# A change to a kernel

A Trainium2 kernel in raw Bass. Each change is traced through the code before it is run; then its result is given, and at the end why.

## The inputs

From the reference program:

~~~python
D_MODEL = 1024
BATCH = 1
SEQ = 1024
DEPTH = 2
GRID_W = 64
Q_BLOCK = 128
HEAD_DIM = 64
EPS = 1e-6
ROPE_THETA = 10000.0
A_HEADS = 8
A_KV_HEADS = 2
A_GROUPS = A_HEADS // A_KV_HEADS
A_Q = A_HEADS * HEAD_DIM
A_KV = A_KV_HEADS * HEAD_DIM
A_OUT = A_Q
B_HEADS = 8
B_NOPE = 64
B_ROPE = 32
B_V = 64
B_Q_LORA = 256
B_KV_LORA = 128
B_OUT = B_HEADS * B_V
C_HEADS = 16
C_KV_HEADS = 4
C_GROUPS = C_HEADS // C_KV_HEADS
C_Q = C_HEADS * HEAD_DIM
C_KV = C_KV_HEADS * HEAD_DIM
WINDOW = 128
EVEN_IN = A_Q + 2 * A_KV + A_OUT + B_Q_LORA + B_KV_LORA + B_ROPE + B_OUT
EVEN_MIX = A_OUT + B_OUT
ODD_IN = C_Q + 2 * C_KV + C_Q
ODD_MIX = C_Q
N_EVEN = (DEPTH + 1) // 2
N_ODD = DEPTH // 2
DEPTH_2 = 1
CHUNK = 64
D_MIX = D_MODEL
D_LRU = D_MIX // 2
LRU_BLOCKS = 8
LRU_BLOCK = D_LRU // LRU_BLOCKS
CONV_WIDTH = 4
LRU_C = 8.0
GLA_HEADS = 4
GLA_DV = (D_MIX - D_LRU) // GLA_HEADS
GLA_DK = GLA_DV // 2
GLA_K = GLA_HEADS * GLA_DK
GLA_V = GLA_HEADS * GLA_DV
GATE_RANK = 16
GATE_TAU = 16.0
def setup_inputs(seed=0):
    out = dict(first_inputs(seed))
    for name, value in second_inputs(seed + 1).items():
        if name != "x":
            out[name + "_2"] = value
    return out
def setup_inputs(seed=0):
    import zlib
    import numpy as np
    out = dict(_drawn_inputs(seed))
    spreads = {}
    factors = {'norm_w': 8.0,
     'a_q_norm': 8.0,
     'a_k_norm': 8.0,
     'b_q_lora_norm': 8.0,
     'b_kv_lora_norm': 8.0,
     'c_sink': 8.0,
     'norm1_2': 2.899,
     'lru_ba_2': 36.326,
     'lru_bi_2': 32.542,
     'gla_b_alpha_2': 8.0,
     'gla_norm_2': 6.818,
     'norm2_2': 4.29,
     'final_norm_2': 7.767,
     'conv_b_2': 3.217}
    for name, (base, spread) in spreads.items():
        noise = np.random.default_rng([zlib.crc32(name.encode()), seed]).standard_normal(out[name].shape)
        drawn = base * np.exp(spread * noise) if base else spread * noise
        out[name] = __import__('jax').numpy.asarray(drawn.astype(out[name].dtype))
    for name, factor in factors.items():
        out[name] = (out[name] * factor).astype(out[name].dtype)
    return out
~~~

## The kernel

This version passes the check below. Parts that the changes do not touch are left out, as marked.

~~~python
from contextlib import ExitStack
import numpy as np
import concourse.bass as bass
from concourse import mybir
F32 = mybir.dt.float32
F32R = mybir.dt.float32r
ALU = mybir.AluOpType
ACT = mybir.ActivationFunctionType
AX_X = mybir.AxisListType.X
P = 128
SEQ = 1024
DM = 1024
TT = SEQ // P
DT = DM // P
HALF = 512
HD = 64
# ... lines 17 to 22 left out
C_HEADS, C_KV = 16, 4
# ... lines 24 to 29 left out
WIN = 3 * P
E_Q, E_K, E_V, E_GA, E_CQ, E_CKV, E_KR, E_GB = 0, 512, 640, 768, 1280, 1536, 1664, 1696
O_Q, O_K, O_V, O_G = 0, 1024, 1280, 1536
S_LX, S_LG, S_Q, S_K, S_V, S_G, S_Z = 0, 512, 1024, 1280, 1536, 2048, 2560
def shape_constants():
# ... lines 35 to 47 left out
    at = angles(tok, B_ROPE)
    ang_b = np.tile(np.concatenate([at, at]), (4, 1))
    rel = np.arange(WIN)[None, :] - P - np.arange(P)[:, None]
    away = np.where(np.abs(rel) <= P, -np.abs(rel), -1e30).astype(f)
    slopes = (2.0 ** (-8.0 * np.arange(1, C_HEADS + 1, dtype=f) / C_HEADS)).astype(f)
    slopes = np.tile(slopes[None, :], (P, 1))
# ... lines 54 to 56 left out
    at, where = 0, {}
# ... lines 58 to 61 left out
class Signal:
    def __init__(self, sem, known):
        self.sem, self.known, self.n, self.values = sem, known, 0, {}
    def up(self, *key, by=1):
        self.n += by
        self.values[key] = self.n
        return self.sem, by
    def landed(self, *key):
        return self.up(*key, by=16)
    def at(self, *key):
        return self.sem, (1 if self.known is None else self.known[key])
    def all_so_far(self):
        return self.sem, self.n
    def steps(self, *names):
        return [Step(self, name) for name in names]
# ... lines 77 to 79 left out
    def up(self, *key):
        return self.chain.up(self.name, *key)
    def at(self, *key):
        return self.chain.at(self.name, *key)
def rows(i, n=P):
    return slice(i * n, (i + 1) * n)
def halves(h):
    return slice(h * HALF, (h + 1) * HALF)
def build(nc, d, where, known):
    pe, act, dve, pool, sp = nc.tensor, nc.scalar, nc.vector, nc.gpsimd, nc.sync
    ctx = ExitStack()
    signals = {}
    def signal(name):
        signals[name] = Signal(ctx.enter_context(nc.semaphore(name)), known[name] if known else None)
        return signals[name]
    BASE = 16512
    def place(name, kb, shape, dt=F32):
        return nc.alloc_sbuf_tensor_at(name, shape, dt, offset=BASE + int(kb * 1024))
    def const(name):
        a, n = where[name]
        return d["consts"][:, a:a + n]
    ps = ctx.enter_context(nc.psum_tensor("ps", [P, 8, HALF], F32))
    def pair(b, r=slice(0, P)):
        return ps[r, b:b + 2, :].rearrange("p b n -> p (b n)")
    MOD = place("MOD", 0, [P, 48])
    COLA = place("COLA", 0.25, [P, P])
    COLB = place("COLB", 0.75, [P, 48])
    GS = place("GS", 1.0, [P, 2, DT])
# ... lines 108 to 118 left out
    IDENT = place("IDENT", 2.0625, [P, P])
    SM = place("SM", 2.5625, [P, 2, 3, TT])
    SLOPE = place("SLOPE", 2.75, [P, C_HEADS])
    SINK = place("SINK", 2.8125, [P, C_HEADS])
    NSINK = place("NSINK", 2.875, [P, C_HEADS])
    X = place("X", 3, [P, DT, SEQ])
    SQX = place("SQX", 35, [P, 3, SEQ])
    MIX = place("MIX", 79.5, [P, DT, SEQ])
    T1 = place("T1", 111.5, [P, 2, SEQ])
# ... lines 128 to 130 left out
    HH = place("HH", 143.5, [P, DT, SEQ], F32R)
    HL = place("HL", 175.5, [P, DT, SEQ], F32R)
# ... lines 133 to 135 left out
    FIRST = Stage(X, SQX, HH, HL)
# ... lines 137 to 142 left out
    def tile(*args, **more):
        tiles.append(Tile(*args, **more))
        return len(tiles) - 1
    def cols(w, c0, m=P):
        v = w.rearrange("(k p) n -> p k n", p=P)
        return lambda dst: [(dst, v[:, :, c0:c0 + m])]
# ... lines 149 to 156 left out
    w_high, w_low, w_used = signal("w_high"), signal("w_low"), signal("w_used")
    ev_act, ev_dve = signal("ev_act"), signal("ev_dve")
    def evicted(t):
        return (ev_act if tiles[t].gone == "act" else ev_dve).at(t)
    def sp_weights(t):
        if t >= 2:
            sp.wait_ge(*w_low.at(t - 2))
        raw, _, _ = places(t)
        for dst, src in tiles[t].pieces(raw):
            sp.dma_start(dst, src).then_inc(*w_loaded[t % 2].landed(t))
    def act_high(t):
        raw, high, _ = places(t)
        user = t - 2
        while user >= 0 and tiles[user].own:
            user -= 2
        act.wait_ge(*w_loaded[t % 2].at(t))
        if user >= 0:
            act.wait_ge(*w_used.at(user))
        act.activation(high[:, :, :], raw[:, :, :], ACT.Copy).then_inc(*w_high.up(t))
    def pool_low(t):
        raw, high, low = places(t)
        pool.wait_ge(*w_high.at(t))
        pool.tensor_tensor(low[:, :, :], raw[:, :, :], high[:, :, :].bitcast(F32), ALU.subtract).then_inc(*w_low.up(t))
    def pe_feature(t, k, high, low):
        s, w = t % 2, tiles[t]
        _, wh, wl = places(t)
# ... lines 183 to 194 left out
    def pe_tile(t, high, low, made=None, beside=None):
        for k in range(tiles[t].kt):
            if made:
                pe.wait_ge(*made(k))
            pe_feature(t, k, high, low)
            if beside:
                beside(k)
    def pe_two_tiles(first, second, high, low, made):
        for k in range(DT - 2):
            pe.wait_ge(*made(k))
            pe_feature(first, k, high, low)
            pe_feature(second, k, high, low)
        for t in (first, second):
            for k in range(DT - 2, DT):
                pe.wait_ge(*made(k))
                pe_feature(t, k, high, low)
    def act_evict(t, dst, func=ACT.Copy, scale=1.0):
        act.wait_ge(*w_used.at(t))
        act.activation(dst, pair(2 * (t % 2), slice(0, tiles[t].out)), func, scale=scale).then_inc(*ev_act.up(t))
    even_in, odd_in, second_in = d["even_w_in"][0], d["odd_w_in"][0], d["w_in_2"][0]
# ... lines 215 to 222 left out
    def nope(i):
        def pieces(dst):
            v = dst.rearrange("p k (h e) -> p k h e", h=2)
            return [(v[:, k, :, :], uq[:, k, 2 * i:2 * i + 2, 0:B_NOPE]) for k in range(2)]
        return pieces
    def ropes(i):
        def pieces(dst):
            v = dst.rearrange("p k (h e) -> p k h e", h=4)
            return [(v[:, k, :, :], uq[:, k, 4 * i:4 * i + 4, B_NOPE:]) for k in range(2)]
        return pieces
    B_PARTS = [("n", 0), ("k", 0), ("r", 0), ("r", 1), ("n", 1), ("k", 1), ("n", 2), ("k", 2), ("n", 3), ("k", 3)]
    uk = d["b_w_uk"][0].rearrange("c h e -> c (h e)")
    B_PROJ = [tile(cols(uk, i * P), kt=1) if part == "k" else tile((nope if part == "n" else ropes)(i), kt=2)
              for part, i in B_PARTS]
    EVEN_FIRST, ODD_FIRST = own_places("EVEN_FIRST", 111.5, 115.5, 63), own_places("ODD_FIRST", 35, 39, 47)
# ... lines 238 to 245 stand in the diff
    S_KEY = [tile(cols(second_in, S_K + i * P)) for i in range(2)]
    S_VAL = [tile(cols(second_in, S_V + i * P)) for i in range(4)]
    S_QRY = [tile(cols(second_in, S_Q + i * P)) for i in range(2)]
    S_GATES = [tile(cols(second_in, c0 + i * P)) for c0 in (S_LG, S_G) for i in range(4)]
    S_OUT = [tile(cols(d["w_out_2"][0], i * P), gone="dve") for i in range(8)]
    def act_two_tiles(first):
        act_high(first)
        act_high(first + 1)
# ... lines 254 to 256 left out
    def act_square(n, f, buffer=None, gain=1.0, made=sq_made, summed=sq_summed, at=FIRST):
# ... lines 258 to 260 left out
        act.activation(buffer[:, f % 2, :], at.x[:, f, :], ACT.Square, scale=gain).then_inc(*made.up(n, f))
    def act_last_square(n, h, buffer=None, gain=1.0, made=sq_made, summed=sq_summed, at=FIRST):
        buffer, f = buffer or at.sq, DT - 1
        act.wait_ge(*summed.at(n, f - 2))
        act.activation(buffer[:, f % 2, halves(h)], at.x[:, f, halves(h)], ACT.Square, scale=gain).then_inc(*made.up(n, f, h))
    def dve_add_last_square(n, h, buffer=SQX, made=sq_made, summed=sq_summed):
# ... lines 267 to 269 left out
        dve.tensor_tensor(buffer[:, 2, halves(h)], buffer[:, 2, halves(h)], buffer[:, f % 2, halves(h)], ALU.add).then_inc(
# ... lines 271 to 278 left out
        for _ in range(n):
            pe.matmul(ps[:, bank, 0:P], IDENT[:, :], IDENT[:, :], start=True, stop=True)
    def pe_token_sums(n, bank, buffer=SQX, summed=sq_summed, by_halves=True):
# ... lines 282 to 295 left out
    def dve_spread(n, rc, at=FIRST, spot=None):
        spot = at.sq[:, 0, :] if spot is None else spot
        dve.wait_ge(*rc_made.at(n))
        for h in range(2):
            dve.tensor_copy(spot[:, halves(h)].rearrange("p (t n) -> p t n", t=4),
                            rc[:, 4 * h:4 * h + 4].unsqueeze(2).to_broadcast([P, 4, P])).then_inc(*spread_made.up(n, h))
    def pe_spread(n, at=FIRST, spot=None, bank=6):
        spot = at.sq[:, 0, :] if spot is None else spot
        for t in range(TT):
            if t % 4 == 0:
                pe.wait_ge(*spread_made.at(n, t // 4))
# ... lines 307 to 318 stand in the diff
                p = f - 1
# ... lines 320 to 332 stand in the diff
            act.activation(HH[:, f, :], mix(f), ACT.Copy).then_inc(*m_high.up(n, f))
    def dve_split_mix(n, mix):
        for f in range(DT):
            dve.wait_ge(*m_high.at(n, f))
            dve.tensor_tensor(HL[:, f, :], mix(f), HH[:, f, :].bitcast(F32), ALU.subtract).then_inc(*m_low.up(n, f))
    def dve_last_residual(t, gate=None, at=FIRST):
        f = DT - 1
        dve.wait_ge(*w_used.at(t))
        for h in range(2):
            dve.scalar_tensor_tensor(at.x[:, f, halves(h)], ps[:, 2 * (t % 2) + h, :], gate[:, f:f + 1] if gate is not None else 1.0,
                                     at.x[:, f, halves(h)], ALU.mult, ALU.add).then_inc(*(ev_dve.up(t) if h else ev_dve.up(t, 0)))
    def dve_residual(t, f, gate=None, at=FIRST):
        dve.wait_ge(*w_used.at(t))
        dve.scalar_tensor_tensor(at.x[:, f, :], pair(2 * (t % 2)), gate[:, f:f + 1] if gate is not None else 1.0, at.x[:, f, :],
                                 ALU.mult, ALU.add).then_inc(*ev_dve.up(t))
    def act_out_tiles(ts, n, more=None, at=FIRST):
# ... lines 349 to 377 left out
        for name, src, n in of:
# ... lines 379 to 393 left out
    x_turned, x_copied, x_spilled, x_back = signal("x_turned"), signal("x_copied"), signal("x_spilled"), signal("x_back")
# ... lines 395 to 439 left out
        for i, (dst, src) in enumerate(packs):
# ... lines 441 to 541 left out
    def act_modulate():
        act.wait_ge(*mod_made.at(0, "gain"))
        for f in range(DT):
            if f % 2 == 0:
# ... lines 546 to 548 left out
                act.activation(T1[:, 0, :], XN[:, f, :], ACT.Identity, bias=MOD[:, f:f + 1],
                               scale=GS[:, 0, f:f + 1]).then_inc(*act_scaled.up(f))
# ... lines 551 to 563 left out
    CQH, CQL = place("CQH", 35, [P, 2, SEQ], F32R), place("CQL", 15, [P, 2, SEQ], F32R)
    CKH, CKL = place("CKH", 23, [P, 1, SEQ], F32R), place("CKL", 27, [P, 1, SEQ], F32R)
# ... lines 566 to 582 left out
    def sp_swap(r, src, dst, parts, width=16):
# ... lines 584 to 615 left out
    def act_rope_copy(t, r, gain, rows_=slice(0, P), square=True, G=None):
# ... lines 617 to 643 left out
    def dve_rope_add(r, dst, cos, sin, rows_=slice(0, P)):
# ... lines 645 to 664 left out
    def pe_even_proj():
        def beside(j, k):
# ... lines 667 to 773 left out
        for j, (hi, lo, gain) in enumerate(((CQH[:, 0, :], CQL[:, 0, :], col["q_lora"][:, 0:1]),
                                            (CQH[:, 1, :], CQL[:, 1, :], col["q_lora"][:, 1:2]),
                                            (CKH[:, 0, :], CKL[:, 0, :], col["kv_lora"][:, 0:1]))):
# ... lines 777 to 858 left out
    QN, KN, QR = place("QN", 143.5, [P, 4, SEQ]), place("KN", 159.5, [P, 4, SEQ]), place("QR", 175.5, [P, 2, SEQ])
# ... lines 860 to 880 left out
    def act_query(D, h, piece):
# ... lines 882 to 888 left out
        else:
            src, at = QR[rows(h % 4, 32), h // 4, :], rope_parts_of(h)[piece - 3]
# ... lines 891 to 896 left out
    def rest_query(eng, D, h, piece):
# ... lines 898 to 907 left out
        else:
            src, parts = QR[rows(h % 4, 32), h // 4, :], rope_parts_of(h)
# ... lines 910 to 1006 left out
    def act_dense(D, beside=None):
# ... lines 1008 to 1043 left out
    def pool_dense(D, beside=None):
# ... lines 1045 to 1095 left out
    def act_attention_a():
        def beside(s):
# ... lines 1098 to 1108 left out
    def pool_attention_a():
        pool.wait_ge(*va_copied.at())
        pool.wait_ge(*w_used.at(EVEN_PROJ[-1]))
        def beside(s):
# ... lines 1113 to 1145 left out
    def pe_b_proj():
        pe.wait_ge(*e_done.at("A", N - 1))
        pe.wait_ge(*uv_low.at())
        for i, t in enumerate(B_PROJ):
            high, low = (CKH, CKL) if B_PARTS[i][0] == "k" else (CQH, CQL)
# ... lines 1151 to 1185 left out
    def dve_b_proj():
        for r in range(2):
            g, dst = BG[:, (r + 1) % 2, :], QR[:, r, :]
# ... lines 1189 to 1198 left out
    def act_attention_b():
        def beside(s):
# ... lines 1201 to 1208 left out
    def pool_attention_b():
        pool.wait_ge(*vb_copied.at(TT - 1))
        pool.wait_ge(*w_used.at(B_PROJ[-1]))
        def beside(s):
# ... lines 1213 to 1240 left out
    def pool_even_out():
        pool_in_turn()
        for t in EVEN_OUT[1:]:
            pool_low(t)
    def dve_even_out():
# ... lines 1246 to 1249 left out
        for f, t in enumerate(EVEN_OUT[:-1]):
            dve_residual(t, f, MOD[:, 16:24])
            dve_add_square(1, f)
        dve_last_residual(EVEN_OUT[-1], MOD[:, 16:24])
# ... lines 1254 to 1257 left out
        dve_spread(1, RC)
    QC, KC = place("QC", 3, [P, DT, SEQ]), place("KC", 35, [P, 2, SEQ])
# ... lines 1260 to 1334 stand in the diff
        dve.wait_ge(*soft.at("two"))
        dve.reciprocal(SP8[:, 3, :], SP8[:, 2, :]).then_inc(*soft.up("over"))
        dve.wait_ge(*soft.at("over"))
        dve.tensor_tensor(SP8[:, 4, :], SP8[:, 1, :], SP8[:, 3, :], ALU.mult).then_inc(*soft.up("z"))
        dve.wait_ge(*soft.at("z"))
        dve.tensor_tensor(SP8[:, 5, :], SP8[:, 4, :], SP8[:, 4, :], ALU.mult).then_inc(*soft.up("zz"))
        dve.memset(SP8[:, 6, :], 1.0 / (2 * terms + 1)).then_inc(*soft.up("sum", terms))
        dve.wait_ge(*soft.at("zz"))
        for k in range(terms - 1, -1, -1):
            dve.wait_ge(*soft.at("sum", k + 1))
            dve.tensor_tensor(SP8[:, 6, :], SP8[:, 6, :], SP8[:, 5, :], ALU.mult).then_inc(*soft.up("times", k))
            dve.wait_ge(*soft.at("times", k))
            dve.tensor_scalar(SP8[:, 6, :], SP8[:, 6, :], 1.0 / (2 * k + 1), None, ALU.add).then_inc(*soft.up("sum", k))
        dve.wait_ge(*soft.at("sum", 0))
        dve.tensor_tensor(SP8[:, 6, :], SP8[:, 6, :], SP8[:, 4, :], ALU.mult).then_inc(*soft.up("atanh"))
        dve.tensor_scalar(SP8[:, 7, :], lam, -1.0, 0.0, ALU.mult, ALU.max).then_inc(*soft.up("max"))
        dve.wait_ge(*soft.at("max"))
        dve.scalar_tensor_tensor(SP8[:, 7, :], SP8[:, 6, :], 2.0, SP8[:, 7, :], ALU.mult, ALU.add).then_inc(*soft.up("plus"))
# ... lines 1353 to 1361 stand in the diff
            dve.wait_ge(*c_key_high.at(0, r))
            dve.tensor_tensor(C_KL[0][rows(r, HD), :], KC[0:HD, 0, :], C_KH[0:HD, 0, :].bitcast(F32),
                              ALU.subtract).then_inc(*c_key_low0.up(0, r))
        for t in range(2):
            dve.wait_ge(*c_query_high.at(t))
            dve.tensor_tensor(C_QL[:, t, :], QC[:, t, :], C_QH[t][:, :].bitcast(F32), ALU.subtract).then_inc(
                *c_query_low0.up(t))
    NG = C_KV * TT
    NU = 2 * NG
    C_KH, C_QL = place("C_KH", 59, [P, C_KV, SEQ], F32R), place("C_QL", 3, [P, DT, SEQ], F32R)
    C_KL = [place(f"C_KL{i}", kb, [P, SEQ], F32R) for i, kb in enumerate((107.5, 149.75, 153.75, 157.75))]
    C_QH = [place(f"C_QH{i}", kb, [P, SEQ], F32R) for i, kb in enumerate((51, 55, 161.75, 165.75))]
    C_VS = place("C_VS", 169.75, [P, 2, TT, P], F32R)
    C_PTH, C_PTL = place("C_PTH", 177.75, [P, 2, 3, 4, P], F32R), place("C_PTL", 189.75, [P, 2, 3, 4, P], F32R)
    C_SB, C_PR = place("C_SB", 143.5, [P, 4, WIN + 1]), place("C_PR", 133.5, [P, 4, WIN + 1])
    C_OT, C_O2 = place("C_OT", 139.53125, [P, HALF]), [place("C_O20", 141.53125, [P, 2 * P]), place("C_O21", 117.75, [P, 2 * P])]
    AWAY, C_RID, C_G = place("AWAY", 75, [P, WIN]), place("C_RID", 76.5, [P, 2 * P]), place("C_G", 77.5, [P, 2, 2 * P])
    BF = [place("BF0", 111.5, [P, 4, WIN]), place("BF1", 127.5, [P, 4, WIN])]
    C_RS, C_RI, C_NM = (place(n, 117.5 + 0.03125 * i, [P, 2, 4]) for i, n in enumerate(("C_RS", "C_RI", "C_NM")))
    c_tables = signal("c_tables")
# ... lines 1382 to 1384 left out
    c_raised, c_high, c_moved, c_key_high, c_query_high, c_sink = signal("c_act").steps(
        "raised", "high", "moved", "key_high", "query_high", "sink")
    c_pool = signal("c_pool")
    c_mixed, c_wide, c_bias, c_v_high, c_values, c_key_low, c_query_low = c_pool.steps(
# ... lines 1389 to 1398 left out
    def pe_c_scores(u):
        g, p = u // 2, u % 2
        i, n = g // TT, g % TT
        lo, hi, _ = window(n)
# ... lines 1403 to 1407 left out
        high, low = C_QH[t % 4], C_QL[:, t, :]
# ... lines 1409 to 1416 left out
    def pe_c_turn(u):
        p = u % 2
        lo, hi, _ = window(u // 2 % TT)
# ... lines 1420 to 1427 left out
    def pe_c_spread(g):
# ... lines 1429 to 1431 left out
        for t in range(2):
            last = pe.transpose(ps[:, 7, rows(t)], C_RID[:, rows(t)], IDENT[:, :])
        last.then_inc(*c_spread.up(g))
    def pe_c_values(g):
        i, n = g // TT, g % TT
        lo, hi, _ = window(n)
# ... lines 1438 to 1442 left out
        for k in range(hi - lo):
            for m, pt in enumerate((C_PTH, C_PTL)):
                last = pe.matmul(ps[:, 6, :], C_VS[:, i % 2, lo + k, :], pt[:, g % 2, k, :, :].rearrange("p h n -> p (h n)"),
# ... lines 1446 to 1458 stand in the diff
                pe_c_spread((u - 3) // 2)
            if u % 2 == 0 and 4 <= u:
                pe_c_values((u - 4) // 2)
    def dve_c_bias(u, j):
        g, hd = u // 2, 2 * (u % 2) + j
# ... lines 1464 to 1469 left out
        if n == 0:
            dve.wait_ge(*c_bias.at(i, hd))
# ... lines 1472 to 1474 left out
    def of_pair(u, pt):
        lo, hi, _ = window(u // 2 % TT)
# ... lines 1477 to 1479 left out
    def dve_c_low(u):
        low, turned = of_pair(u, C_PTL)
        high, _ = of_pair(u, C_PTH)
        dve.wait_ge(*c_high.at(u))
        dve.tensor_tensor(low, turned, high.bitcast(F32), ALU.subtract).then_inc(*c_low.up(u))
# ... lines 1485 to 1487 left out
            dve.wait_ge(*c_wide.at(g - 2))
        dve.reciprocal(C_RI[:, g % 2, :], C_RS[:, g % 2, :]).then_inc(*c_inverse.up(g))
# ... lines 1490 to 1495 stand in the diff
                          ps[:, 7, 0:2 * P].rearrange("p (t n) -> p t n", t=2), mix_pair(i, n),
                          ALU.mult).then_inc(*c_gated.up(g))
    def dve_c_add(g):
# ... lines 1499 to 1501 left out
        for e in range(2):
            high, low = (x.rearrange("p (t e n) -> p e t n", t=2, e=2)[:, e]
                         for x in (ps[0:HD, 6, :], C_OT[0:HD, :]))
            last = dve.tensor_tensor(C_O2[g % 2][rows(e, HD), :].rearrange("p (t n) -> p t n", t=2), high, low, ALU.add)
        last.then_inc(*c_added.up(g))
    def dve_attention_c():
        dve.wait_ge(*c_sinks.at())
        for u in range(NU + 6):
# ... lines 1510 to 1517 left out
                dve_c_gate((u - 4) // 2)
            if u % 2 == 1 and 5 <= u < NU + 5:
# ... lines 1520 to 1532 stand in the diff
        if i:
            act.wait_ge(*c_raised.at(16 * i - 1, 1))
        act.activation(C_SB[:, :, WIN:WIN + 1], NSINK[:, 4 * i:4 * i + 4].unsqueeze(2), ACT.Copy).then_inc(*c_sink.up(i))
    def act_c_raise(u, j):
        g, hd = u // 2, 2 * (u % 2) + j
        lo, hi, _ = window(g % TT)
        c0 = WIN - (hi - lo) * P
# ... lines 1540 to 1542 left out
        act.activation(C_PR[:, hd, c0:WIN + 1], C_SB[:, hd, c0:WIN + 1], ACT.Exp, bias=C_NM[:, g % 2, hd:hd + 1], scale=-1.0,
                       accum_out=C_RS[:, g % 2, hd:hd + 1]).then_inc(*c_raised.up(u, j))
    def act_c_high(u):
        high, turned = of_pair(u, C_PTH)
        act.wait_ge(*c_turned.at(u))
        if u >= 4:
            act.wait_ge(*c_summed.at(u // 2 - 2))
        act.activation(high, turned, ACT.Copy).then_inc(*c_high.up(u))
    def act_c_move(g):
# ... lines 1552 to 1558 stand in the diff
                act.wait_ge(*c_sink.at(u // 16))
            if u < NU:
# ... lines 1561 to 1567 left out
            if i < C_KV:
                if u % 16 == 5:
                    act_c_keys(i)
                elif u % 16 in (7, 9):
                    act_c_query(2 * i + (u % 16 - 7) // 2)
# ... lines 1573 to 1583 left out
    def pool_c_bias(i, hd):
        if i >= 2:
            pool.wait_ge(*c_biased.at(16 * (i - 1) - 1, 1))
        c_pool_in_turn()
        pool.tensor_scalar(BF[i % 2][:, hd, :], AWAY[:, :], SLOPE[:, 4 * i + hd:4 * i + hd + 1], None, ALU.mult).then_inc(
            *c_bias.up(i, hd))
    def pool_c_keys(i):
        base = (i % 2) * HD
        for r in range(2):
            pool.wait_ge(*c_key_high.at(i, 1))
            c_pool_in_turn()
            pool.tensor_tensor(C_KL[i][rows(r, HD), :], KC[base:base + HD, i // 2, :],
                               C_KH[base:base + HD, i, :].bitcast(F32), ALU.subtract).then_inc(*c_key_low.up(i, r))
    def pool_c_query(t):
        pool.wait_ge(*c_query_high.at(t))
        c_pool_in_turn()
        pool.tensor_tensor(C_QL[:, t, :], QC[:, t, :], C_QH[t % 4][:, :].bitcast(F32), ALU.subtract).then_inc(
            *c_query_low.up(t))
    def pool_c_wide(g):
# ... lines 1603 to 1606 left out
        pool.tensor_copy(C_RID[:, :].rearrange("p (h n) -> p h n", h=4),
                         C_RI[:, g % 2, :].unsqueeze(2).to_broadcast([P, 4, HD])).then_inc(*c_wide.up(g))
    def pool_c_mix(g):
        i, n = g // TT, g % TT
        mix = mix_pair(i, n)
        pool.wait_ge(*c_added.at(g))
        c_pool_in_turn()
# ... lines 1614 to 1620 stand in the diff
            if u % 2 == 0 and 2 <= u <= NU:
                pool_c_wide((u - 2) // 2)
# ... lines 1623 to 1625 left out
            if i < C_KV:
                if u % 16 in (1, 2, 3, 4):
                    pool_c_bias(i, u % 16 - 1)
# ... lines 1629 to 1634 left out
            elif u % 16 == 6 and u < NU:
                c_pool_in_turn()
                pool_low(ODD_OUT[0])
                pool.wait_ge(*w_low.at(ODD_OUT[0]))
# ... lines 1639 to 1642 left out
    def sp_odd_out():
        sp.wait_ge(*c_values.at(C_KV - 1))
# ... lines 1645 to 1664 left out
    def act_odd_out():
        act.wait_ge(*c_mixed.at(NG - 1))
        act_split_mix(1, mix_of)
        def gained(f, h=None):
            gain = col["final_norm"][:, f:f + 1]
# ... lines 1670 to 1820 left out
    def pe_second_proj():
        def beside(j, k):
# ... lines 1823 to 2036 left out
        dve_normalize(2, GAINS, None, turned="gained")
# ... lines 2038 to 2094 left out
        act_out_tiles(S_OUT, 3, more, at=LAST)
# ... lines 2096 to 2111 left out
        dve_last_residual(t, at=LAST)
# ... lines 2113 to 2117 left out
    NPAIR, NPROD, RING, HK, NPLAIN = D_FF // P, 7, 6, DT // 2, 2
# ... lines 2119 to 2122 left out
    WSR = place("WSR", 95, [P, RING, HK, P])
# ... lines 2124 to 2198 left out
        src = WSR[:, q % RING, :, :] if is_sum(j, o) else w_block(*plain_block(j, o))
# ... lines 2200 to 2334 left out
        for i, dst in enumerate({M3: (CG[:, N2], CU[:, N2]), M5: (CG[:, N1],), M2: (CU[:, N1],)}[o]):
# ... lines 2336 to 2428 left out
    def dve_add(j, name, after, dst, a, b, op=ALU.add, copied=None, waits=()):
# ... lines 2430 to 2435 left out
    def dve_after(j, o):
        bank = [ps[:, b, :] for b in range(4)]
# ... lines 2438 to 2637 left out
_INS = ["x", "c", "norm_w", "ada_w", "ada_b", "even_w_in", "a_q_norm", "a_k_norm", "b_q_lora_norm", "b_kv_lora_norm",
        "b_w_uq", "b_w_uk", "b_w_uv", "even_w_out", "odd_w_in", "c_sink", "odd_w_out", "final_norm", "norm1_2",
# ... lines 2640 to 2642 left out
def kernel(**inputs):
# ... lines 2644 to 2648 left out
    def program(known):
        nc = bacc.Bacc("TRN2", target_bir_lowering=False, num_devices=1)
# ... lines 2651 to 2656 stand in the diff
    r = run_bass_kernel_spmd(nc, [{f"in_{name}": a for name, a in arrays.items()}], core_ids=[0])
    return r.results[0]["out_x"]
~~~

## The check

Each version is built for the chip and then run in the instruction-level simulator with its race detector on. The run must end, and the outputs must be finite and agree with the reference within bounds. A version can fail by a data race, a semaphore race, a deadlock, NaN or inf, wrong values, a read of memory that it has not written, or a refusal by the build. The simulator fills memory that was never written with NaN and refuses most reads of bytes that still belong to an earlier tile. The race detector takes semaphore waits and drains, with what follows from them, as order. Queue order serves between TensorE's matmuls and transposes, except in the row-tile case below; on another engine it does not order a compute instruction's write after an earlier compute instruction's read, whatever the distance. It also counts as data races, when nothing orders them, two engines on one PSUM bank and 32-partition quadrant, reads included; two matmuls from different row tiles of one tiling mode into one bank and quadrant; and two Pool instructions in which different Q7 cores both read or both write the same 16 partitions, the cores being counted from each operand's start partition. A wait on an engine's compute instruction covers its earlier compute instructions. Most reads of SBUF or PSUM bytes last written under another tensor's name are refused, padding included.

## Change 1, to the kernel above

~~~diff
--- before.py
+++ after.py
@@ -238,8 +238,6 @@
     EVEN_OUT = [tile(cols(d["even_w_out"][0], i * P), gone="dve", own=None if i else EVEN_FIRST) for i in range(8)]
     KEYS_FIRST, LRU_FIRST = own_places("KEYS_FIRST", 59, 63, 67), own_places("LRU_FIRST", 67.25, 71.25, 75.25)
     ODD_KV = [tile(cols(odd_in, O_K + i * P), own=None if i else KEYS_FIRST) for i in range(4)]
-    ODD_Q = [tile(cols(odd_in, O_Q + i * P)) for i in range(8)]
-    ODD_GATES = [tile(cols(odd_in, O_G + i * P)) for i in range(8)]
     ODD_OUT = [tile(cols(d["odd_w_out"][0], i * P), gone="dve", own=None if i else ODD_FIRST) for i in range(8)]
     S_LRU = [tile(cols(second_in, S_LX + i * P), own=None if i else LRU_FIRST) for i in range(4)]
     S_Z16 = tile(cols(second_in, S_Z, 16), m=16, stacked=True)
@@ -307,12 +305,14 @@
             last = pe.transpose(pair(bank)[:, rows(t)], spot[:, rows(t)], IDENT[:, :])
         last.then_inc(*spread_turned.up(n))
     n_scaled, n_high, n_low = signal("n_scaled"), signal("n_high"), signal("n_low")
-    def dve_normalize(n, gain, shift, turned=None, at=FIRST):
+    def dve_normalize(n, gain, shift, turned=None, at=FIRST, plain=None):
         dve.wait_ge(*spread_turned.at(turned or n))
         for f in range(DT + 1):
             if f < DT:
                 if f >= 2:
                     dve.wait_ge(*n_low.at(n, f - 2))
+                    if plain:
+                        dve.wait_ge(*plain.at(f - 2))
                 dve.scalar_tensor_tensor(T1[:, f % 2, :], at.x[:, f, :], gain[:, f:f + 1], pair(6), ALU.mult,
                                          ALU.mult).then_inc(*n_scaled.up(n, f))
             if f:
@@ -320,13 +320,15 @@
                 dve.wait_ge(*n_high.at(n, p))
                 dve.scalar_tensor_tensor(at.low[:, p, :], T1[:, p % 2, :], shift[:, p:p + 1] if shift is not None else 0.0,
                                          at.high[:, p, :].bitcast(F32), ALU.add, ALU.subtract).then_inc(*n_low.up(n, p))
-    def act_normalize(n, shift, beside={}, at=FIRST):
+    def act_normalize(n, shift, beside={}, at=FIRST, plain=None):
         for f in range(DT):
             if f in beside:
                 beside[f]()
             act.wait_ge(*n_scaled.at(n, f))
             act.activation(at.high[:, f, :], T1[:, f % 2, :], ACT.Identity,
                            bias=shift[:, f:f + 1] if shift is not None else 0.0).then_inc(*n_high.up(n, f))
+            if plain:
+                plain(f)
     m_high, m_low = signal("m_high"), signal("m_low")
     def act_split_mix(n, mix):
         for f in range(DT):
@@ -1260,75 +1262,279 @@
     VC, VFC = place("VC", 43, [P, TT, C_KV * HD]), place("VFC", 51, [P, 2, SEQ])
     vc_turned, vc_copied = signal("vc_turned"), signal("vc_copied")
     soft = signal("soft")
-    ODD_PROJ = ODD_KV + ODD_Q + ODD_GATES
     GATE67 = place("GATE67", 103.5, [P, 26, SEQ])
     def mix_of(f):
         return GATE67[:, 25 * (f - 6), :] if f >= 6 else MIX[:, f, :]
     def mix_pair(i, n):
         return GATE67[:, 0:26:25, rows(n)] if i == C_KV - 1 else MIX[:, 2 * i:2 * i + 2, rows(n)]
+    NB, ORING, K1, K2, T_1, T_2 = 8, 4, slice(0, DT // 2), slice(DT // 2, DT), halves(0), halves(1)
+    ONE, TWO, THREE, FOUR, FIVE, SIX, SEVEN = range(1, 8)
+    O_ORDER = [(THREE, FIVE, TWO, SIX, FOUR, SEVEN, ONE)] * (NB - 1) + [(SEVEN, ONE, THREE, FIVE, TWO, SIX, FOUR)]
+    O_STEPS = [(j, o) for j in range(NB) for o in O_ORDER[j]]
+    O_SUMS = {FIVE: ((0, 0), (0, 1), ALU.add), TWO: ((1, 0), (1, 1), ALU.add), ONE: ((0, 0), (1, 1), ALU.add),
+              SEVEN: ((0, 1), (1, 1), ALU.subtract), SIX: ((1, 0), (0, 0), ALU.subtract)}
+    O_PLAIN = {THREE: (0, 0), FOUR: (1, 1)}
+    O_SHARES = {ONE: ((0, 0, 1), (1, 1, 1)), TWO: ((1, 0, 1), (1, 1, -1)), THREE: ((0, 1, 1), (1, 1, 1)),
+                FOUR: ((0, 0, 1), (1, 0, 1)), FIVE: ((0, 1, 1), (0, 0, -1)), SIX: ((1, 1, 1),), SEVEN: ((0, 0, 1),)}
+    EARLY, LATE = ODD_KV[2] % 2, ODD_KV[3] % 2
+    O_RAW = place("O_RAW", 79.5, [P, DT, SEQ])
+    O_HIGH = place("O_HIGH", 79.5, [P, DT, SEQ], F32R)
+    O_S3, O_S3R = place("O_S3", 59, [P, 2, DT // 2, HALF], F32R), place("O_S3R", 67, [P, DT // 2, HALF])
+    O_W = [[place("O_W00", 111.5, [P, DT, P]), place("O_W01", 115.5, [P, DT, P])],
+           [place("O_W10", 127.5 + 4 * LATE, [P, DT, P]), place("O_W11", 135.5 + 4 * LATE, [P, DT, P])]]
+    O_SLOT = (119.5, 123.5, 127.5 + 4 * EARLY, 135.5 + 4 * EARLY)
+    O_WH = [place(f"O_WH{i}", kb, [P, DT // 2, P], F32R) for i, kb in enumerate(O_SLOT)]
+    O_WL = [place(f"O_WL{i}", kb + 2, [P, DT // 2, P], F32R) for i, kb in enumerate(O_SLOT)]
+    O_WS = [place(f"O_WS{i}", kb + 2, [P, DT // 2, P]) for i, kb in enumerate(O_SLOT)]
+    GST = place("GST", 51, [P, 2, SEQ])
+    O_RSUM = {THREE: O_S3R[:, :, :], SIX: O_RAW[:, K1, T_2], FOUR: O_RAW[:, K2, T_1], ONE: O_RAW[:, K2, T_2], SEVEN: O_RAW[:, K1, T_1]}
+    O_X = {THREE: (O_S3[:, 0], O_S3[:, 1]), FIVE: (HH[:, K2, T_2], HL[:, K2, T_2]), TWO: (HH[:, K1, T_1], HL[:, K1, T_1]),
+           SIX: (HH[:, K1, T_2], HL[:, K1, T_2]), FOUR: (HH[:, K2, T_1], HL[:, K2, T_1]),
+           SEVEN: (O_HIGH[:, K1, T_2], O_HIGH[:, K1, T_1]), ONE: (O_HIGH[:, K2, T_1], O_HIGH[:, K2, T_2])}
+    ow_in, od_used = [signal("od_w_in0"), signal("od_w_in1")], signal("od_used")
+    od_wsum, od_wlow = signal("od_pool").steps("wsum", "wlow")
+    od_raw, od_high, od_whigh, od_copied, gate_made = signal("od_act").steps("raw", "high", "whigh", "copied", "gate")
+    od_sum, od_low, od_added = signal("od_dve").steps("sum", "low", "added")
+    gates_out = [signal("gates_out0"), signal("gates_out1")]
+    gates_in = [signal(f"gates_in{i}") for i in range(C_KV)]
+    def od_step(j, o):
+        return O_STEPS.index((j, o))
+    def od_end(j):
+        return len(O_ORDER[j]) * (j + 1) - 1
+    def od_sharers(j, g, n):
+        return [o for o in O_ORDER[j] if any(share[:2] == (g, n) for share in O_SHARES[o])]
+    def od_moved(j, o, g, n):
+        return (od_copied if od_sharers(j, g, n)[0] == o else od_added).at(j, o, g, n)
+    def od_whole(j, g, n):
+        return od_moved(j, od_sharers(j, g, n)[-1], g, n)
+    def od_out(j, g, n):
+        return GST[:, g, halves(n)] if j < C_KV else QC[:, 2 * (j - C_KV) + g, halves(n)]
+    def od_block(j, g, c):
+        return O_W[j % 2][g][:, (K1, K2)[c], :]
+    def sp_odd_pair(j):
+        if j >= 2:
+            sp.wait_ge(*od_wlow.at(od_end(j - 2)))
+        elif j == 1:
+            sp.wait_ge(*w_used.at(ODD_KV[3]))
+        else:
+            sp.wait_ge(*n_low.at(1, DT - 1))
+            sp.wait_ge(*od_raw.at(DT - 1))
+        c0 = O_G + 2 * P * j if j < C_KV else O_Q + 2 * P * (j - C_KV)
+        for g in range(2):
+            for dst, src in cols(odd_in, c0 + g * P)(O_W[j % 2][g][:, :, :]):
+                sp.dma_start(dst, src).then_inc(*ow_in[j % 2].landed(j, g))
+    def sp_gates_out(j):
+        for g in range(2):
+            sp.wait_ge(*gate_made.at(j, g))
+            sp.dma_start(d["gates"][:, 2 * j + g, :], GST[:, g, :]).then_inc(*gates_out[g].landed(j))
+    def sp_gates_in():
+        for f in range(8):
+            if f == 0:
+                sp.wait_ge(*od_used.at(od_step(NB - 1, SEVEN)))
+                for g in range(2):
+                    sp.wait_ge(*gates_out[g].at(C_KV - 1))
+            elif f == 4:
+                sp.wait_ge(*od_used.at(od_step(NB - 1, ONE)))
+            elif f == 7:
+                sp.wait_ge(*od_used.at(od_end(NB - 1)))
+            sp.dma_start(mix_of(f), d["gates"][:, f, :]).then_inc(*gates_in[f // 2].landed(f))
     def sp_odd_proj():
-        for t in ODD_PROJ[:3]:
+        for t in ODD_KV[:3]:
             sp_weights(t)
         sp.wait_ge(*ev_dve.at(EVEN_OUT[-1]))
         sp.dma_start(d["spill"], X[:, :, :]).then_inc(*x_spilled.landed(1))
-        for i, t in enumerate(ODD_PROJ[3:]):
-            sp_weights(t)
-            if i == 0:
-                sp.dma_start(AWAY[:, :], const("away")).then_inc(*c_tables.landed(0))
-                sp.dma_start(SLOPE[:, :], const("slopes")).then_inc(*c_tables.landed(1))
-                sp.dma_start(SINK[:, :], d["c_sink"][0:1, :].to_broadcast([P, C_HEADS])).then_inc(*c_tables.landed(2))
+        sp_weights(ODD_KV[3])
+        sp.dma_start(AWAY[:, :], const("away")).then_inc(*c_tables.landed(0))
+        sp.dma_start(SLOPE[:, :], const("slopes")).then_inc(*c_tables.landed(1))
+        sp.dma_start(SINK[:, :], d["c_sink"][0:1, :].to_broadcast([P, C_HEADS])).then_inc(*c_tables.landed(2))
+        for j in range(NB):
+            sp_odd_pair(j)
+            if 2 <= j < 2 + C_KV:
+                sp_gates_out(j - 2)
+        sp_gates_in()
+    def pe_odd_free(q):
+        j, o = O_STEPS[q]
+        for g, n, _ in O_SHARES[o]:
+            pe.wait_ge(*od_moved(j, o, g, n))
+    def pe_odd_product(q):
+        j, o = O_STEPS[q]
+        bank = q % 8
+        pe.wait_ge(*od_wlow.at(q))
+        if q >= 8:
+            pe_odd_free(q - 8)
+        elif bank < 4:
+            pe.wait_ge(*evicted(ODD_KV[2 + (bank // 2 != EARLY)]))
+        else:
+            pe.wait_ge(*vc_copied.at(bank // 2 - 2))
+        high, low = O_X[o]
+        for k in range(DT // 2):
+            if j == 0 and o in O_RSUM and k % 2 == 0:
+                pe.wait_ge(*od_low.at(o, k // 2))
+            for m, (w, x) in enumerate(((O_WH, high), (O_WH, low), (O_WL, high))):
+                last = pe.matmul(ps[:, bank, :], w[q % ORING][:, k, :], x[:, k, :], start=(k == 0 and m == 0),
+                                 stop=(k == DT // 2 - 1 and m == 2))
+        last.then_inc(*od_used.up(q))
     def pe_odd_proj():
-        pe_two_tiles(ODD_PROJ[0], ODD_PROJ[1], HH, HL, lambda k: n_low.at(1, k))
-        for i, t in enumerate(ODD_PROJ):
-            if i >= 2:
-                pe_tile(t, HH, HL)
-            if 4 <= i < 6:
-                f = i - 4
-                pe.wait_ge(*ev_act.at(ODD_KV[2 + f]))
+        pe_two_tiles(ODD_KV[0], ODD_KV[1], HH, HL, lambda k: n_low.at(1, k))
+        pe_tile(ODD_KV[2], HH, HL)
+        pe_tile(ODD_KV[3], HH, HL)
+        for q in range(len(O_STEPS)):
+            pe_odd_product(q)
+            if q < 2:
+                pe.wait_ge(*ev_act.at(ODD_KV[2 + q]))
                 for t in range(TT):
-                    last = pe.transpose(pair(4 + 2 * f)[:, rows(t)], VFC[:, f, rows(t)], IDENT[:, :])
-                last.then_inc(*vc_turned.up(f))
+                    last = pe.transpose(pair(4 + 2 * q)[:, rows(t)], VFC[:, q, rows(t)], IDENT[:, :])
+                last.then_inc(*vc_turned.up(q))
+    def act_odd_high(o):
+        for i in range(2):
+            act.wait_ge(*od_sum.at(o, i))
+            if o == THREE:
+                act.wait_ge(*w_used.at(ODD_KV[0]))
+            elif o in (SIX, FOUR):
+                act.wait_ge(*w_used.at(ODD_KV[3]))
+            else:
+                act.wait_ge(*od_low.at(SIX if o == SEVEN else FOUR, i))
+            c = slice(2 * i, 2 * i + 2)
+            act.activation(O_X[o][0][:, c, :], O_RSUM[o][:, c, :], ACT.Copy).then_inc(*od_high.up(o, i))
+    def act_odd_weight(q):
+        j, o = O_STEPS[q]
+        if o in O_SUMS:
+            act.wait_ge(*od_wsum.at(q))
+            src = O_WS[q % ORING][:, :, :]
+        else:
+            act.wait_ge(*ow_in[j % 2].at(j, 1))
+            if q >= ORING:
+                act.wait_ge(*od_used.at(q - ORING))
+            else:
+                act.wait_ge(*w_used.at(ODD_KV[2]))
+                act.wait_ge(*w_low.at(ODD_KV[3]))
+            src = od_block(j, *O_PLAIN[o])
+        act.activation(O_WH[q % ORING][:, :, :], src, ACT.Copy).then_inc(*od_whigh.up(q))
+    def act_odd_copies(q):
+        j, o = O_STEPS[q]
+        act.wait_ge(*od_used.at(q))
+        for g, n, sign in O_SHARES[o]:
+            if od_sharers(j, g, n)[0] == o:
+                if j == 0:
+                    act.wait_ge(*vc_turned.at(1))
+                elif j < C_KV:
+                    act.wait_ge(*gates_out[g].at(j - 1))
+                else:
+                    act.wait_ge(*x_spilled.at(1))
+                act.activation(od_out(j, g, n), ps[:, q % 8, :], ACT.Copy, scale=float(sign)).then_inc(*od_copied.up(j, o, g, n))
+    def act_odd_gates(j):
+        for g in range(2):
+            for n in range(2):
+                act.wait_ge(*od_whole(j, g, n))
+            act.activation(GST[:, g, :], GST[:, g, :], ACT.Silu).then_inc(*gate_made.up(j, g))
     def act_odd_proj():
-        act_two_tiles(ODD_PROJ[0])
-        act_normalize(1, MOD[:, 24:32])
+        act_two_tiles(ODD_KV[0])
+        def plain(f):
+            act.activation(O_RAW[:, f, :], T1[:, f % 2, :], ACT.Identity, bias=MOD[:, 24 + f:25 + f]).then_inc(*od_raw.up(f))
+        act_normalize(1, MOD[:, 24:32], plain=plain)
+        act_high(ODD_KV[2])
         act.activation(SP8[:, 0, :], col["lambda"], ACT.Abs).then_inc(*soft.up("abs"))
         act.wait_ge(*soft.at("abs"))
         act.activation(SP8[:, 1, :], SP8[:, 0, :], ACT.Exp, scale=-1.0).then_inc(*soft.up("exp"))
-        def evict(i, t):
-            if i < 4:
-                act_evict(t, (KC, VFC)[i // 2][:, i % 2, :])
-            elif i < 12:
-                if i == 4:
-                    act.wait_ge(*x_spilled.at(1))
-                act_evict(t, QC[:, i - 4, :], scale=HD ** -0.5)
+        for i in range(2):
+            act_evict(ODD_KV[i], KC[:, i, :], scale=HD ** -0.5)
+        act_high(ODD_KV[3])
+        act_odd_high(THREE)
+        for q in range(ORING - 1):
+            act_odd_weight(q)
+        for i in range(2):
+            act_evict(ODD_KV[2 + i], VFC[:, i, :])
+        act_odd_high(SIX)
+        act_odd_high(FOUR)
+        act_odd_weight(ORING - 1)
+        act_odd_high(SEVEN)
+        act_odd_high(ONE)
+        for q, (j, o) in enumerate(O_STEPS):
+            s = q % len(O_ORDER[0])
+            if ORING <= q + ORING - 1 < len(O_STEPS):
+                act_odd_weight(q + ORING - 1)
+            if s == 0 and 1 <= j <= C_KV:
+                act_odd_gates(j - 1)
+            if s < 2 and j < C_KV:
+                continue
+            for p in range(3 if s == 2 and j < C_KV else 1):
+                act_odd_copies(q - (2 - p if s == 2 and j < C_KV else 0))
+            if j == NB - 1 and s == 3:
+                act_c_keys(0)
+            elif j == NB - 1 and s in (4, 5):
+                act_c_query(s - 4)
+    def pool_odd_sum(q):
+        j, o = O_STEPS[q]
+        if o not in O_SUMS:
+            return
+        a, b, op = O_SUMS[o]
+        pool.wait_ge(*ow_in[j % 2].at(j, 1))
+        if q >= ORING:
+            pool.wait_ge(*od_used.at(q - ORING))
+        else:
+            pool.wait_ge(*w_used.at(ODD_KV[2]))
+            pool.wait_ge(*w_low.at(ODD_KV[3]))
+        pool.tensor_tensor(O_WS[q % ORING][:, :, :], od_block(j, *a), od_block(j, *b), op).then_inc(*od_wsum.up(q))
+    def pool_odd_low(q):
+        j, o = O_STEPS[q]
+        pool.wait_ge(*od_whigh.at(q))
+        src = O_WS[q % ORING][:, :, :] if o in O_SUMS else od_block(j, *O_PLAIN[o])
+        pool.tensor_tensor(O_WL[q % ORING][:, :, :], src, O_WH[q % ORING][:, :, :].bitcast(F32),
+                           ALU.subtract).then_inc(*od_wlow.up(q))
+    def pool_odd_proj():
+        for t in ODD_KV:
+            pool_low(t)
+        pool_odd_sum(0)
+        for q in range(len(O_STEPS)):
+            if q + 1 < len(O_STEPS):
+                pool_odd_sum(q + 1)
+            pool_odd_low(q)
+        pool.wait_ge(*od_wlow.at(od_end(NB - 1)))
+        pool.wait_ge(*c_tables.at(2))
+        for hd in range(4):
+            pool_c_bias(0, hd)
+            pool.wait_ge(*c_bias.at(0, hd))
+    def dve_odd_sum(o):
+        for i in range(2):
+            c, e = slice(2 * i, 2 * i + 2), slice(DT // 2 + 2 * i, DT // 2 + 2 * i + 2)
+            r11, r12, r21, r22 = O_RAW[:, c, T_1], O_RAW[:, c, T_2], O_RAW[:, e, T_1], O_RAW[:, e, T_2]
+            if o == THREE:
+                dve.wait_ge(*od_raw.at(DT // 2 + 2 * i + 1))
+                dve.wait_ge(*w_used.at(ODD_KV[0]))
+                a, b, op = r12, r22, ALU.subtract
+            elif o == SIX:
+                dve.wait_ge(*od_sum.at(THREE, i))
+                a, b, op = r11, r12, ALU.add
+            elif o == FOUR:
+                a, b, op = r21, r11, ALU.subtract
+            elif o == ONE:
+                dve.wait_ge(*od_sum.at(THREE, i))
+                a, b, op = r11, r22, ALU.add
             else:
-                if i == 12:
-                    act_c_keys(0)
-                elif i < 15:
-                    act_c_query(i - 13)
-                if i == 19:
-                    act.wait_ge(*w_used.at(t))
-                act_evict(t, mix_of(i - 12), ACT.Silu)
-        act_high(ODD_PROJ[2])
-        evict(0, ODD_PROJ[0])
-        evict(1, ODD_PROJ[1])
-        for i, t in enumerate(ODD_PROJ):
-            if i >= 2:
-                if i + 1 < len(ODD_PROJ):
-                    act_high(t + 1)
-                evict(i, t)
-    def pool_odd_proj():
-        for i, t in enumerate(ODD_PROJ):
-            pool_low(t)
-            if 12 <= i < 16:
-                pool.wait_ge(*w_low.at(t))
-                if i == 12:
-                    pool.wait_ge(*c_tables.at(2))
-                    pool.wait_ge(*n_low.at(1, DT - 1))
-                pool_c_bias(0, i - 12)
-                pool.wait_ge(*c_bias.at(0, i - 12))
-    def dve_odd_proj():
-        dve_normalize(1, GS[:, 1, :], MOD[:, 24:32])
+                for before in (SIX, FOUR, ONE):
+                    dve.wait_ge(*od_sum.at(before, i))
+                a, b, op = r21, r22, ALU.add
+            dve.tensor_tensor(O_RSUM[o][:, c, :], a, b, op).then_inc(*od_sum.up(o, i))
+    def dve_odd_low(o):
+        for i in range(2):
+            c = slice(2 * i, 2 * i + 2)
+            dve.wait_ge(*od_high.at(o, i))
+            dve.tensor_tensor(O_X[o][1][:, c, :], O_RSUM[o][:, c, :], O_X[o][0][:, c, :].bitcast(F32),
+                              ALU.subtract).then_inc(*od_low.up(o, i))
+    def dve_odd_adds(q):
+        j, o = O_STEPS[q]
+        for g, n, sign in O_SHARES[o]:
+            sharers = od_sharers(j, g, n)
+            i = sharers.index(o)
+            if i:
+                dve.wait_ge(*od_used.at(q))
+                for share in O_SHARES[o]:
+                    if od_sharers(j, *share[:2])[0] == o:
+                        dve.wait_ge(*od_copied.at(j, o, *share[:2]))
+                dve.wait_ge(*od_moved(j, sharers[i - 1], g, n))
+                dve.tensor_tensor(od_out(j, g, n), od_out(j, g, n), ps[:, q % 8, :],
+                                  ALU.add if sign > 0 else ALU.subtract).then_inc(*od_added.up(j, o, g, n))
+    def dve_softplus():
         lam, terms = col["lambda"], 9
         dve.wait_ge(*soft.at("exp"))
         dve.tensor_scalar(SP8[:, 2, :], SP8[:, 1, :], 2.0, None, ALU.add).then_inc(*soft.up("two"))
@@ -1353,9 +1559,23 @@
         dve.wait_ge(*soft.at("plus"))
         for j, f in enumerate((-LRU_C, -2 * LRU_C, LRU_C)):
             dve.tensor_scalar(NSP[:, j, :], SP8[:, 7, :], f, None, ALU.mult).then_inc(*soft.up("scaled", j))
+    def dve_odd_proj():
+        dve_normalize(1, GS[:, 1, :], MOD[:, 24:32], plain=od_raw)
+        for o in (THREE, SIX, FOUR, ONE, SEVEN):
+            dve_odd_sum(o)
+            if o == SIX:
+                dve_odd_low(THREE)
+        dve_odd_low(SIX)
+        dve_odd_low(FOUR)
         for f in range(2):
             dve.wait_ge(*vc_turned.at(f))
             dve.tensor_copy(VC[:, :, rows(f)], pair(4 + 2 * f).rearrange("p (t n) -> p t n", t=TT)).then_inc(*vc_copied.up(f))
+        dve_odd_low(SEVEN)
+        dve_odd_low(ONE)
+        for q, (j, o) in enumerate(O_STEPS):
+            dve_odd_adds(q)
+            if q == od_end(1):
+                dve_softplus()
         dve.wait_ge(*c_tables.at(2))
         dve.tensor_scalar(NSINK[:, :], SINK[:, :], -1.0, None, ALU.mult).then_inc(*c_sinks.up())
         for r in range(2):
@@ -1446,13 +1666,20 @@
                                  start=(k == 0 and m == 0), stop=(k == hi - lo - 1 and m == 1))
         last.then_inc(*c_summed.up(g))
     def pe_attention_c():
-        pe.wait_ge(*vc_copied.at(1))
-        pe.wait_ge(*ev_act.at(ODD_PROJ[-2]))
+        last = len(O_STEPS)
+        def banks_free(*banks):
+            for q in range(last - 8, last):
+                if q % 8 in banks:
+                    pe_odd_free(q)
         for u in range(NU + 4):
+            if u == 0:
+                banks_free(0, 1)
             if u < NU:
                 pe_c_scores(u)
-            if u == 1:
-                pe.wait_ge(*ev_act.at(ODD_PROJ[-1]))
+            if u in (1, 2):
+                banks_free(2 * u, 2 * u + 1)
+            elif u in (3, 4):
+                banks_free((7, 6)[u - 3])
             if 1 <= u <= NU:
                 pe_c_turn(u - 1)
             if u % 2 == 1 and 3 <= u < NU + 3:
@@ -1490,6 +1717,8 @@
     def dve_c_gate(g):
         i, n = g // TT, g % TT
         dve.wait_ge(*c_spread.at(g))
+        if n == 0:
+            dve.wait_ge(*gates_in[i].at(2 * i + 1))
         if g >= 2:
             dve.wait_ge(*c_mixed.at(g - 2))
         dve.tensor_tensor(C_G[:, g % 2, :].rearrange("p (t n) -> p t n", t=2),
@@ -1520,13 +1749,18 @@
                 dve_c_add((u - 5) // 2)
     def act_c_keys(i):
         base = (i % 2) * HD
+        if i == 0:
+            act.wait_ge(*od_used.at(od_step(NB - 1, THREE)))
         for r in range(2):
             act.activation(C_KH[rows(r, HD), i, :], KC[base:base + HD, i // 2, :], ACT.Copy).then_inc(*c_key_high.up(i, r))
     def act_c_query(t):
         if t >= 4:
             act.wait_ge(*c_scored.at(2 * (8 * (t // 2 - 2) + 7) + t % 2, 1))
         else:
-            act.wait_ge(*vc_turned.at(1))
+            for g in range(2):
+                act.wait_ge(*gates_out[g].at(C_KV - 1))
+        for n in range(2):
+            act.wait_ge(*od_whole(C_KV + t // 2, t % 2, n))
         act.activation(C_QH[t % 4][:, :], QC[:, t, :], ACT.Copy).then_inc(*c_query_high.up(t))
     def act_c_sinks(i):
         act.wait_ge(*c_sinks.at())
@@ -1552,7 +1786,7 @@
         act.wait_ge(*c_summed.at(g))
         act.activation(C_OT[0:HD, :], ps[HD:P, 6, :], ACT.Copy).then_inc(*c_moved.up(g))
     def act_attention_c():
-        act.wait_ge(*w_used.at(ODD_PROJ[-1]))
+        act.wait_ge(*od_used.at(od_end(NB - 1)))
         for u in range(NU + 5):
             if u % 16 == 0 and u < NU:
                 act_c_sinks(u // 16)
@@ -1614,7 +1848,7 @@
         pool.tensor_tensor(mix, C_O2[g % 2][:, :].rearrange("p (t n) -> p t n", t=2),
                            C_G[:, g % 2, :].rearrange("p (t n) -> p t n", t=2), ALU.mult).then_inc(*c_mixed.up(g))
     def pool_attention_c():
-        pool.wait_ge(*w_used.at(ODD_PROJ[-1]))
+        pool.wait_ge(*od_used.at(od_end(NB - 1)))
         pool.wait_ge(*vc_copied.at(1))
         pool_c_values(0)
         for u in range(NU + 6):
@@ -2651,6 +2885,7 @@
         d = {name: nc.dram_tensor(f"in_{name}", a.shape, F32, kind="ExternalInput").ap() for name, a in arrays.items()}
         d["out"] = nc.dram_tensor("out_x", (1, SEQ, DM), F32, kind="ExternalOutput").ap()
         d["spill"] = nc.dram_tensor("spill", (P, DT, SEQ), F32, kind="Internal").ap()
+        d["gates"] = nc.dram_tensor("gates", (P, DT, SEQ), F32, kind="Internal").ap()
         return nc, build(nc, d, where, known)
     _, known = program(None)
     nc, _ = program(known)
~~~

### Trace

1. The diff in order.
 - Tiles: 16 tiles (ODD_Q, ODD_GATES) go.
 - Normalize: gains `plain`, a second ACT output from T1.
 - New block: seven products per feature pair, 8 pairs, 56 steps. It adds O_RAW/O_HIGH at 79.5, O_S3/O_S3R at 59/67, weight places, GST at 51, and od_*/ow_in/gates_* semaphores.
 - SP: loads pairs, stores gates to DRAM and reloads them.
 - PE: product q goes to bank q%8. ACT and DVE share the evictions, and Pool makes weight sums and lows.
 - DVE: the softplus moves to q=13.
 - Attention C: new bank waits, gate waits and end-of-projection waits. `d["gates"]` is added.

2. Algebra. Write A11=(0,0), A12=(0,1), A21=(1,0), A22=(1,1). ONE is (A11+A22)(r11+r22), TWO (A21+A22)r11, THREE A11(r12-r22), FOUR A22(r21-r11), FIVE (A11+A12)r22, SIX (A21-A11)(r11+r12), SEVEN (A12-A22)(r21+r22). O_SHARES gives C11=1+4-5+7, C12=3+5, C21=2+4, C22=1-2+3+6, which is right. The 1/8 scale leaves Q and goes to K (`KC ... scale=HD ** -0.5`), so the scores are the same.

3. Does SEVEN read a destroyed r21? The sum FOUR overwrites (K2,T1) with r21-r11, and ONE overwrites (K2,T2) with r11+r22. SEVEN adds these two slots and gets r21+r22, with fp32 rounding only. It waits for SIX, FOUR and ONE before overwriting r11. THREE waits od_raw 5 and 7, covering rows c and e. SIX and ONE wait for THREE before replacing r12 and r22.

4. Splits in place.
 - SEVEN's high goes to O_HIGH[K1,T2], over SIX's sum, after `od_low.at(SIX, i)`.
 - ONE's high goes to [K2,T1], over FOUR's sum, which the SEVEN sum also reads. The wait on `od_low.at(FOUR, i)` covers that earlier DVE read.
 - ONE's low overwrites [K2,T2], also read by the SEVEN sum. The chain od_low(FOUR) to od_high(ONE) to DVE orders it.
 - Names: every read of O_HIGH follows an O_HIGH write, and every O_RAW read follows O_RAW writes.
 - HH/HL blocks for SIX and FOUR change only after `w_used.at(ODD_KV[3])`. FIVE and TWO use untouched blocks. O_S3 and O_S3R wait for w_used(ODD_KV[0]), whose places are 59 to 71.

5. T1. DVE writes T1[f%2] for f>=2 after n_low(f-2) and od_raw(f-2), so both ACT reads are over. O_W00/O_W01 (111.5 to 119.5) overwrite T1 after n_low(1,7) and od_raw(7).

6. Weight ring. Slots are 4 KiB: WH 2 KiB, then WS and WL on the same 2 KiB.
 - For q>=4 the writer waits od_used(q-4). WL is written after whigh(q), which followed wsum(q).
 - For q<4 the waits are w_used(ODD_KV[2]) and w_low(ODD_KV[3]). `places` is left out; the EARLY/LATE offsets fit raw at 119.5+4s, high at 127.5+4s and low at 135.5+4s.
 - Pair 1 waits w_used(ODD_KV[3]), and pair j>=2 waits od_wlow(end(j-2)): pair 2 at q=6, pair 7 at q=41.
 - ow_in is waited only at the second DMA's full total (32, 64, ...), and the next pair on it is issued after both readers passed. No partial count is trusted, as the Trainium skill's DMA page requires for a completion semaphore.

7. Does the start deadlock? ACT evicts KV0 and KV1, which frees the banks for KV2 and KV3, then splits KV3. weight(1) needs wsum(1), which Pool issues before low(0). wsum(2) comes after low(0), whose whigh(0) is done. ACT then evicts KV2/KV3 and PE runs products 0 and 1, each followed by a transpose. DVE issues low THREE, SIX and FOUR before waiting vc_turned, and product 0 needs only low THREE. No cycle.

8. PSUM. Products 0 to 3 wait for KV eviction and 4 to 7 for vc_copied(0 or 1). Product 8 waits for all shares of product 0, and so on. ACT and DVE may both read one bank: can they collide? Before its add DVE waits od_copied for every ACT share of that product. In the last order SEVEN, ONE, THREE, ... ONE copies (1,1) and adds (0,0); the same wait orders them. PE waits both before reuse. The PSUM page's bank × quadrant rule is met.

9. Gate buffer.
 - j=0 copies to GST wait vc_turned(1), since VFC lies there.
 - j=1 steps 7, 8, 9 are copied at ACT iteration 9. Silu of pair 0 is at iteration 7, after od_whole.
 - SP issues the store after pair 2, which needs wlow(6).
 - j=3 is stored after pair 5 (wlow(27)), with gate_made(3) at ACT iteration 28. Weights already queued through 31 keep PE running, so no cycle.
 - Each gates_out[g] has one store in flight, because gate_made(j+1) implies gates_out(j).

10. Late overlap.
 - Reload of f=0..3 waits SEVEN of pair 7 (q=49), f=4..6 waits ONE (q=50), and f=7 at 203.5 (HL row 7) waits q=55. All follow the last gates_out totals, so DRAM reads are ordered.
 - dve_c_gate waits gates_in[i] at the second DMA, 32. mix_pair(3) is f=6,7, under GATE67, the name the DMA used.
 - C_KH (59 to 75) waits THREE of pair 7. C_QH0/1 (51, 55) wait gates_out(3). C_KL0 (107.5) is written by DVE after its add for q=55.
 - BF0 (111.5 to 117.5) waits od_wlow(55), which covers the Pool and ACT readers of O_W00/O_W01.
 - QC (3 to 35) waits x_spilled. act_c_query waits od_whole(4+t//2, t%2, n), matching od_out.

11. Attention banks. Steps 48..55 own banks 0..7. The score and turn bank lines are left out. Frees of 0,1 before scores, 2,3 before turn(0), 4,5 before turn(1), 7 before spread(0) and 6 before values(0) agree with printed banks 7 and 6. The old code waited for one pair before scores and the other before turn(0), which fits scores in 0,1.

12. Later tiles. Removing 16 tiles keeps parity. ODD_OUT[1] now looks back to ODD_KV[3], a weaker wait, but act_odd_out first waits c_mixed(NG-1). SP waited od_used(55) before reaching sp_odd_out, so the ring at 119.5/123.5 is free. Operands are legal: Pool never touches PSUM, and each DVE add has one PSUM input.

13. Weighing. No fault was met. The riskiest access is ONE's high over the slot that the SEVEN sum reads, closed by `act.wait_ge(*od_low.at(SIX if o == SEVEN else FOUR, i))`. What remains is the unprinted places and score banks. The forecast is a pass.

Verdict before the run: it passes the check (chance of passing: 85 in 100).

### Result

The version passed the check. It also gave the right result on a Trainium2 chip.

## Why change 1 passed

A near version failed with a semaphore race:

~~~text
SemaphoreRace: SP (I-556) increments semaphore 187:od_w_in from 32 to 48 and is not ordered after Activation (I-16297)'s wait for it >= 32, which can be met by SP (I-553) (incremented it to 16), SP (I-554) (incremented it to 32) and also by SP (I-554) (incremented it to 32) and this update: on hardware the wait may pass after either.
~~~

From that version to this one (the hunks that bear on the fault; 4 others are left out):

~~~diff
--- before.py
+++ after.py
@@ -1292,9 +1292,10 @@
            SIX: (HH[:, K1, T_2], HL[:, K1, T_2]), FOUR: (HH[:, K2, T_1], HL[:, K2, T_1]),
            SEVEN: (O_HIGH[:, K1, T_2], O_HIGH[:, K1, T_1]), ONE: (O_HIGH[:, K2, T_1], O_HIGH[:, K2, T_2])}
-    ow_in, od_wsum, od_whigh, od_wlow, od_used = (signal("od_w_in"), signal("od_wsum"), signal("od_whigh"), signal("od_wlow"),
-                                              signal("od_used"))
-    od_raw, od_sum, od_high, od_low = signal("od_raw"), signal("od_sum"), signal("od_high"), signal("od_low")
-    od_copied, od_added = signal("od_copied"), signal("od_added")
-    gate_made, gates_out, gates_in = signal("gate_made"), signal("gates_out"), signal("gates_in")
+    ow_in, od_used = [signal("od_w_in0"), signal("od_w_in1")], signal("od_used")
+    od_wsum, od_wlow = signal("od_pool").steps("wsum", "wlow")
+    od_raw, od_high, od_whigh, od_copied, gate_made = signal("od_act").steps("raw", "high", "whigh", "copied", "gate")
+    od_sum, od_low, od_added = signal("od_dve").steps("sum", "low", "added")
+    gates_out = [signal("gates_out0"), signal("gates_out1")]
+    gates_in = [signal(f"gates_in{i}") for i in range(C_KV)]
     def od_step(j, o):
         return O_STEPS.index((j, o))
@@ -1322,19 +1323,20 @@
         for g in range(2):
             for dst, src in cols(odd_in, c0 + g * P)(O_W[j % 2][g][:, :, :]):
-                sp.dma_start(dst, src).then_inc(*ow_in.landed(j, g))
+                sp.dma_start(dst, src).then_inc(*ow_in[j % 2].landed(j, g))
     def sp_gates_out(j):
         for g in range(2):
             sp.wait_ge(*gate_made.at(j, g))
-            sp.dma_start(d["gates"][:, 2 * j + g, :], GST[:, g, :]).then_inc(*gates_out.landed(j, g))
+            sp.dma_start(d["gates"][:, 2 * j + g, :], GST[:, g, :]).then_inc(*gates_out[g].landed(j))
     def sp_gates_in():
         for f in range(8):
             if f == 0:
                 sp.wait_ge(*od_used.at(od_step(NB - 1, SEVEN)))
-                sp.wait_ge(*gates_out.at(C_KV - 1, 1))
+                for g in range(2):
+                    sp.wait_ge(*gates_out[g].at(C_KV - 1))
             elif f == 4:
                 sp.wait_ge(*od_used.at(od_step(NB - 1, ONE)))
             elif f == 7:
                 sp.wait_ge(*od_used.at(od_end(NB - 1)))
-            sp.dma_start(mix_of(f), d["gates"][:, f, :]).then_inc(*gates_in.landed(f))
+            sp.dma_start(mix_of(f), d["gates"][:, f, :]).then_inc(*gates_in[f // 2].landed(f))
     def sp_odd_proj():
         for t in ODD_KV[:3]:
@@ -1401,5 +1403,5 @@
             src = O_WS[q % ORING][:, :, :]
         else:
-            act.wait_ge(*ow_in.at(j, 1))
+            act.wait_ge(*ow_in[j % 2].at(j, 1))
             if q >= ORING:
                 act.wait_ge(*od_used.at(q - ORING))
@@ -1467,5 +1469,5 @@
             return
         a, b, op = O_SUMS[o]
-        pool.wait_ge(*ow_in.at(j, 1))
+        pool.wait_ge(*ow_in[j % 2].at(j, 1))
         if q >= ORING:
             pool.wait_ge(*od_used.at(q - ORING))
~~~

The easiest place to break is the weight loading. Pair 1 is deliberately issued while pair 0's data may still be awaited: `sp_odd_pair(1)` waits only `w_used.at(ODD_KV[3])`.

What keeps this right is `ow_in[j % 2].landed(j, g)`, read by `ow_in[j % 2].at(j, 1)`. Pair 0 takes `od_w_in0` to 32 and pair 1 counts on `od_w_in1`. The next increment of `od_w_in0`, 32 to 48, is pair 2's. It is issued only after `od_wlow.at(od_end(j - 2))`, step 6. That Pool low follows `od_whigh` of step 6, so both ACT's and Pool's waits for pair 0 have passed.

The near version used one `od_w_in`. Its message shows ACT waiting for 32 while I-556 raises it from 32 to 48. Likely I-553 and I-554 are pair 0's two loads and I-556 is pair 1's first.

The deciding rule is in the message: a wait that different increments can meet is a semaphore race. The DMA page of the Trainium skill gives the hardware ground: two DMAs in flight on one semaphore can fill each other's count, so data may still be stale. `gates_out[g]` and `gates_in[f // 2]` apply the same separation. The near version had their single-semaphore forms too, but its message names only `od_w_in`, so it does not show whether they would be reported.

The trace in hindsight. Step 6 decided it: it found that the next pair on the same `ow_in` is issued "after both readers passed", with pair 2 at step 6 and pair 7 at step 41. Both numbers recount correctly. Step 9 closed `gates_out` the same way, and step 10 read `gates_in[i]` at its full 32. Step 13 ranked another access, the ONE split in place, as riskiest; the near run instead shows the shared load semaphore as a place that really broke.



Step 6 rested on the left-out `places`, and step 11 on the left-out score and turn banks. The pass settles both for the simulator; the reported chip result adds only that the output was right there.

To carry over. When loads are prefetched a pair ahead, check that a DMA semaphore's next increment is ordered after every wait on its previous total, or after the increments that make up that total. Otherwise, as here with two buffer pairs, give each its own semaphore.
